# A change to a kernel

A Trainium2 kernel in Tile. Each change is traced through the code before it is run; then its result is given, and at the end why.

## The inputs

From the reference program:

~~~python
D_MODEL = 1024
BATCH = 1
SEQ = 128
DEPTH = 2
DEC_BATCH = 1
DEC_SEQ = 256
PAST_LEN = 128
GRID_W = 64
ROPE_THETA = 10000.0
EPS = 1e-6
Q_BLOCK = 128
N_MOD = 9
D_FF = 2816
DA_HEADS = 6
DA_QK = 32
DA_V = 2 * DA_QK
DA_WIDTH = DA_HEADS * DA_V
MLA_HEADS = 6
MLA_Q_RANK = 256
MLA_KV_RANK = 128
MLA_NOPE = 64
MLA_ROPE = 32
MLA_V = 64
MLA_WIDTH = MLA_HEADS * MLA_V
S5_WIDTH = D_MODEL - DA_WIDTH - MLA_WIDTH
S5_CH = 16
S5_GROUPS = S5_WIDTH // S5_CH
S5_STATE = 64
MIX_WIDTH = DA_WIDTH + MLA_WIDTH + S5_WIDTH
IN_SIZES = (DA_HEADS * 2 * DA_QK, DA_HEADS * 2 * DA_QK, DA_WIDTH, MLA_Q_RANK, MLA_KV_RANK, MLA_ROPE, S5_WIDTH)
IN_COLS = 3 * DA_WIDTH + MLA_Q_RANK + MLA_KV_RANK + MLA_ROPE + S5_WIDTH
kernel_name = 'hybrid_dit_diffattn_mla_s5_step'
F32 = jnp.float32
~~~

The reference program's inputs, by name, type and shape:

~~~text
x_prompt: float32 [1, 128, 1024]
x_sample: float32 [1, 256, 1024]
cache_diff_k: float32 [1, 2, 128, 6, 64]
cache_diff_v: float32 [1, 2, 128, 6, 64]
cache_mla_ckv: float32 [1, 2, 128, 128]
cache_mla_kpe: float32 [1, 2, 128, 32]
state_s5_re: float32 [1, 2, 2, 16, 64]
state_s5_im: float32 [1, 2, 2, 16, 64]
c: float32 [1, 1024]
c_ctx: float32 [1024]
w_ada: float32 [2, 1024, 9216]
b_ada: float32 [2, 9216]
norm_w: float32 [2, 3, 1024]
ffn_w_in: float32 [2, 2, 1024, 5632]
ffn_w_out: float32 [2, 2, 2816, 1024]
w_in: float32 [2, 1024, 1824]
diff_lambda: float32 [2, 4, 32]
diff_subln_w: float32 [2, 64]
mla_q_norm_w: float32 [2, 256]
mla_w_q_up: float32 [2, 256, 576]
mla_kv_norm_w: float32 [2, 128]
mla_w_kv_up: float32 [2, 128, 768]
s5_a_re: float32 [2, 2, 16, 64]
s5_a_im: float32 [2, 2, 16, 64]
s5_log_step: float32 [2, 2, 16]
s5_b_re: float32 [2, 2, 16, 64, 16]
s5_b_im: float32 [2, 2, 16, 64, 16]
s5_c_re: float32 [2, 2, 16, 16, 64]
s5_c_im: float32 [2, 2, 16, 16, 64]
s5_d: float32 [2, 16, 16]
s5_w_glu: float32 [2, 256, 256]
s5_b_glu: float32 [2, 256]
w_out: float32 [2, 1024, 1024]
final_norm_w: float32 [1024]
~~~

## The kernel

This version passes the check below. Parts that the changes do not touch are left out, as marked.

~~~python
# ... lines 1 to 5 stand in the diff
from concourse import mybir
from concourse._compat import with_exitstack
F32 = mybir.dt.float32
FR = mybir.dt.float32r
I32 = mybir.dt.int32
AF = mybir.ActivationFunctionType
ALU = mybir.AluOpType
AX = mybir.AxisListType
D = 1024
NS = 256
NP = 128
NT = NS + NP
DEPTH = 2
# ... lines 19 to 24 stand in the diff
GW = 64
NCH = NT // 8
RAWB, SPB = 3, 2
WIN_PAIRS = 7
DA_SCALE = 32 ** -0.5
MLA_SCALE = 96 ** -0.5
# ... lines 31 to 37 stand in the diff
    for name, n in spec:
        out[name] = (o, o + n)
# ... lines 40 to 43 left out
CO, NCONST = _offsets(_CONST)
def _layout(inp):
# ... lines 46 to 69 left out
    wc = np.moveaxis(perm_cols(np.moveaxis(w[:, 768:], 1, -1)), -1, 1)
# ... lines 71 to 117 left out
    ps = sn.transpose(1, 0, 2).reshape(NS, 32).T
    const = {
# ... lines 120 to 127 stand in the diff
    d['const'] = np.concatenate([const[n] for n, _ in _CONST], 1)
    return {k: np.ascontiguousarray(v, dtype=np.float32) for k, v in d.items()}
# ... lines 130 to 139 left out
def trunk(ctx, tc, I, O):
    nc = tc.nc
    V, S, G, T = nc.vector, nc.scalar, nc.gpsimd, nc.tensor
    cst = ctx.enter_context(tc.tile_pool(name="cst", bufs=1))
    wp = ctx.enter_context(tc.tile_pool(name="wp", bufs=3))
    sp = ctx.enter_context(tc.tile_pool(name="sp", bufs=1))
    dr = ctx.enter_context(tc.tile_pool(name="dr", bufs=2, space=bass.MemoryType.DRAM))
    psp = ctx.enter_context(tc.tile_pool(name="psp", bufs=7, space=bass.MemoryType.PSUM))
    def bank(name):
        return psp.tile([128, 512], F32, tag="P", name=name)
    sm = cst.tile([128, NSMALL], F32, name="sm")
    nc.scalar.dma_start(sm[:, :NEARLY], I['small'][:, :NEARLY])
    co = cst.tile([128, NCONST], F32, name="co")
    def SMV(n):
        return sm[:, SM[n][0]:SM[n][1]]
    ident = co[:, CO['ident'][0]:CO['ident'][1]]
    cosT = co[:, CO['cos'][0]:CO['cos'][1]].rearrange("p (t e) -> p t e", t=2)
    sinT = co[:, CO['sin'][0]:CO['sin'][1]].rearrange("p (t e) -> p t e", t=2)
    perm = co[:, CO['perm'][0]:CO['perm'][1]]
    cosF = co[:, CO['cosF'][0]:CO['cosF'][1]]
# ... lines 160 to 171 stand in the diff
        return (eng or V).tensor_tensor(out, a, b, op=op)
    def mul(out, a, b, eng=None):
        return tt(out, a, b, ALU.mult, eng)
    def add(out, a, b, eng=None):
        return tt(out, a, b, ALU.add, eng)
    def sub(out, a, b, eng=None):
        return tt(out, a, b, ALU.subtract, eng)
    def ts(out, a, s1, s2=None, op0=ALU.mult, op1=ALU.add):
        if s2 is None:
            V.tensor_scalar(out, a, s1, None, op0=op0)
        else:
            V.tensor_scalar(out, a, s1, s2, op0=op0, op1=op1)
    def stt(out, a, s, b, op0, op1):
# ... lines 185 to 205 stand in the diff
    fillers = []
    cur = {}
    prepset = set()
    first_steps = set()
    def fill(n=1):
        for _ in range(n):
            if fillers:
                fillers.pop(0)()
# ... lines 214 to 218 left out
    def ada_steps(l, g):
        w = 512 if g < 4 else 256
        units = 8 if g < 4 else 4
        st = {}
        def unit(u):
            raw = load(I['wada'][l, g * 8 + u])
            if u == 0:
                st['ps'] = psp.tile([128, 512], F32, tag="ada", name="adaps", bufs=1)
            ps = st['ps']
            for kk in range(8 // units):
                k = u * (8 // units) + kk
                for q in range(4):
                    c0 = kk * 1024 + q * w
                    T.matmul(ps[32 * q:32 * q + 32, 0:w], conds[:, k, :], raw[:, c0:c0 + w],
                             start=(k == 0), stop=(k == 7))
            if u == units - 1:
                ad = sp.tile([128, 512], F32, tag="ad", name="ad")
                act(ad[:, :w], ps[:, :w], AF.Copy)
                pt = bank("adapt")
                nch = w // 128
                for c in range(nch):
                    T.transpose(pt[:, c * 128:(c + 1) * 128], ad[:, c * 128:(c + 1) * 128], ident)
                b0 = g * 16
                pv = pt[:, 0:nch * 128].rearrange("p (c q x) -> p q c x", c=nch, q=4)[:, :, :, 0:2]
                ov = adaT[l][:, b0:b0 + 4 * nch, :].rearrange("p (q c) x -> p q c x", c=nch)
                bv = bada[:, l, b0:b0 + 4 * nch].rearrange("p (q c) -> p q c", c=nch)
                for q in range(4):
                    add(ov[:, q], pv[:, q], bv[:, q, :, None].broadcast_to([128, nch, 2]))
        return [lambda u=u: unit(u) for u in range(units)]
# ... lines 248 to 262 left out
    def new_h():
        return [[sp.tile([128, NT + 2], FR, tag=f"h{x}{k}", name=f"h{x}{k}") for k in range(NB)] for x in "hl"]
    class Norm:
        def __init__(self):
            self.acc = sp.tile([128, NT], F32, tag="acc", name="acc")
        def block(self, k):
            if k == 0:
                act(self.acc, xT[:, 0, :], AF.Square)
            else:
# ... lines 272 to 294 stand in the diff
        for _ in range(3):
            mul(a, x, y)
            stt(a, a, -0.5, y, ALU.mult, ALU.mult)
            z = tmp(n)
# ... lines 299 to 315 stand in the diff
            act(hh[:, a:b], xT[:, k, a:b], AF.Copy, scale=s[:, k, c:c + 1])
            stt(hl[:, a:b], xT[:, k, a:b], s[:, k, c:c + 1], hh[:, a:b], ALU.mult, ALU.subtract)
# ... lines 318 to 324 left out
    def open_ffn():
        cur['stack'] = ExitStack()
        cur['fp'] = cur['stack'].enter_context(tc.tile_pool(name="ffn", bufs=1, reuse_waits="tile"))
    def ffn(l, i, h, norm, gate, after, quiet=0, started=()):
        hh, hl = h
        fp = cur['fp']
        with cur['stack']:
# ... lines 332 to 336 left out
            def up_post(j, ps):
                q = [n for n, (a, c) in enumerate(QUARTERS) if a <= j < a + c][0]
                if q not in hq:
                    new_quarter(q)
# ... lines 341 to 347 stand in the diff
                for z in (1, 0):
                    V.tensor_copy(bb[:, z], ps[z][:, NT:NT + 2])
                    mul(t[:, z], ps[z][:, 0:NT], R)
                sl = fp.tile([128, NT], F32, tag="sl", name="sl", bufs=2)
                for c, a, b in CR:
                    act(sl[:, a:b], t[:, 1, a:b], AF.Silu, bias=bb[:, 1, c:c + 1])
                    stt(sl[:, a:b], t[:, 0, a:b], bb[:, 0, c:c + 1], sl[:, a:b], ALU.add, ALU.mult)
                act(dh[:, jj, :], sl, AF.Copy)
                st['last'] = sub(dl[:, jj, :], sl, dh[:, jj, :])
# ... lines 357 to 367 left out
            def up_first():
                ws = [up_weights(j) for j in range(1)]
                pss = [[bank("up"), bank("up")] for _ in range(1)]
                for k in range(NB):
                    for w, ps in zip(ws, pss):
# ... lines 373 to 380 stand in the diff
                raw = raw[:, :n * 256].rearrange("p (k z n) -> p k z n", k=n, z=2)
                ps = [bank("down"), bank("down")]
# ... lines 383 to 394 left out
            def fill_after():
                if fillers and fillers[0] in first_steps:
                    with tc.issue_after(st['last'].ins):
# ... lines 398 to 403 stand in the diff
                up_first()
# ... lines 405 to 453 left out
    lamv = cst.tile([128, 2], F32, name="lamv")
# ... lines 455 to 461 left out
    def s5_common(pool):
# ... lines 463 to 465 left out
        pr = pool.tile([128, 2, 2, 32], F32, tag="lamp", name="lamp")
        mul(pr, lv[:, :, 0::2, :], lv[:, :, 1::2, :])
        ein = tmp(36)
        V.tensor_reduce(ein[:, 32:36].rearrange("p (l x) -> p l x", l=2), pr, axis=AX.X, op=ALU.add)
        V.tensor_copy(ein[:, 0:32], SMV('lstep'))
# ... lines 471 to 479 stand in the diff
        vexp(e, x, 32)
# ... lines 481 to 489 left out
        for _ in range(2):
# ... lines 491 to 511 left out
    def s5_prep(l, s5p):
        P = {'pool': s5p}
# ... lines 514 to 556 left out
                P['O'] = s5p.tile([128, 2, 16, 9, 16], F32, tag="O", name="Otab")
# ... lines 558 to 655 left out
    def mixer(l, h, norm, P, s5stack, after, gate):
        oh, ol = [None], [None]
        with ExitStack() as ctx2:
            mp = ctx2.enter_context(tc.tile_pool(name="mix", bufs=1, reuse_waits="tile"))
            hh, hl = h
            kT = mp.tile([128, 3, 512], F32, tag="kT", name="kT")
# ... lines 662 to 667 stand in the diff
                n = 256 if u < WIN_PAIRS else 96
                raw = load(I['win'][l, :, 2048 * u:2048 * u + 8 * n], 8 * n)[:, :8 * n]
# ... lines 670 to 676 stand in the diff
                pss = [bank("pj") for _ in ws]
                order = [(k, z) for k in range(NB) for z in range(len(ws))]
                if not outer:
                    order.sort(key=lambda kz: kz[1])
# ... lines 681 to 697 stand in the diff
            def rope_f(dst, src, p=slice(0, 128)):
                ps = bank("rot")
                T.matmul(ps[p, 0:NS], perm[p, p], src, start=True, stop=True)
                a = t384("ra")
                mul(a[p, :NS], src, cosF[p])
                b = t384("rb")
                mul(b[p, :NS], ps[p, 0:NS], sinF[p])
                add(dst, a[p, :NS], b[p, :NS])
            def evac(ps):
                t, bb = scaled(ps)
                for c, lo_, hi_ in CR:
                    biased(t[:, lo_:hi_], t, bb, c)
# ... lines 710 to 717 stand in the diff
                return out
# ... lines 719 to 724 stand in the diff
                    T.transpose(pt[:, i * 128:(i + 1) * 128], t[:, i * 128:(i + 1) * 128], ident)
# ... lines 726 to 732 stand in the diff
                t, bb = scaled(ps)
                for c, lo_, hi_ in CR:
                    biased(uT[:, z, lo_:hi_], t, bb, c)
            vv = mp.tile([96, 8, 8, 16], F32, tag="vv", name="vv")
# ... lines 737 to 761 left out
                m = [mp.tile([128, 384], F32, tag="t384", name="s5m", bufs=8) for _ in range(4)]
# ... lines 763 to 769 left out
                h2 = mp.tile([128, 2, 384], F32, tag="t768", name="hst", bufs=4)
# ... lines 771 to 790 left out
            def s5_demod(d):
# ... lines 792 to 795 left out
                m = [mp.tile([128, 384], F32, tag="t384", name="s5m", bufs=8) for _ in range(4)]
# ... lines 797 to 803 left out
                for g2 in range(2):
# ... lines 805 to 807 left out
                    sub(f[1][:, :, so], mv[2][p, :, si], mv[3][p, :, si])
                    fr = F[p, :, d * 8:d * 8 + 8, g2, :]
# ... lines 810 to 830 stand in the diff
            for hf in range(2):
                pt = bank("ut")
# ... lines 833 to 848 left out
            p5 = product(5)
            v0, v1 = evac(p4[0]), evac(p4[1])
# ... lines 851 to 857 stand in the diff
            wg = mp.tile([128, 2, 256], F32, tag="wg", name="wg")
            nc.scalar.dma_start(wg, I['wsm'][l, :, 1920:2432].rearrange("p (k n) -> p k n", k=2))
            py = [bank("py"), bank("py")]
# ... lines 861 to 873 left out
            nc.gpsimd.dma_start(O['ndv'][l], vtm[:, 3])
# ... lines 875 to 928 stand in the diff
            def rope(dst, src, nh, t):
                a = t384("rsa").rearrange("p (h e) -> p h e", e=32)[:, 0:nh]
                b = t384("rsb").rearrange("p (h e) -> p h e", e=32)[:, 0:nh]
                mul(a, src, cosT[:, t, None, :].broadcast_to([128, nh, 32]))
                for x in range(2):
                    sv = src[:, :, 16 * x:16 * x + 16].rearrange("p n (h e) -> p n h e", h=2)
                    mul(b[:, :, 16 * x:16 * x + 16].rearrange("p n (h e) -> p n h e", h=2), sv[:, :, ::-1, :],
# ... lines 936 to 954 stand in the diff
                    T.transpose(pt[:, kt * 128:(kt + 1) * 128], w[:, kt * 128:(kt + 1) * 128], ident)
                S.copy(dst, pt[:, 0:nk * 128].rearrange("p (k n) -> p k n", k=nk))
# ... lines 957 to 966 left out
            def wtiles():
# ... lines 968 to 986 stand in the diff
                def __init__(self, b, h2, t, wt):
                    self.b, self.h2, self.t, self.wt = b, h2, t, wt
                    self.n, self.k0 = (384, 0) if t < 2 else (128, 384)
                def scores(self):
                    t, n = self.t, self.n
# ... lines 992 to 1004 stand in the diff
                    t = self.t
# ... lines 1006 to 1010 left out
            def mla_keys(b):
# ... lines 1012 to 1018 stand in the diff
            class MLA:
                def __init__(self, h_, t, wt):
                    self.h, self.t, self.wt = h_, t, wt
                    self.n, self.k0 = (384, 0) if t < 2 else (128, 384)
                def scores(self):
                    t, n = self.t, self.n
# ... lines 1025 to 1032 stand in the diff
                    t = self.t
                    wtrans(wT[:, :, t * 128:(t + 1) * 128] if t < 2 else wTp, self.w, self.n // 128)
                    if t == 2 and self.h % 2 == 1:
# ... lines 1036 to 1042 stand in the diff
            def mla_q(t):
# ... lines 1044 to 1067 stand in the diff
                for b in range(3):
                    wt = []
                    for h2 in range(2):
                        for t in range(3):
                            sq_.append((kind, b, h2, t, wt))
# ... lines 1073 to 1092 stand in the diff
                    f()
                if 0 <= i < len(units):
                    kind, b, h2, t, wt = units[i]
                    if t == 0:
                        wt.append(wtiles())
                    objs[i] = DA(b, h2, t, wt) if kind == 'da' else MLA(2 * b + h2, t, wt)
# ... lines 1099 to 1106 stand in the diff
                for z in range(2):
                    w = split(raw[:, :, z, :], 8, 128)
# ... lines 1109 to 1122 left out
    def open_s5(l):
        st = ExitStack()
        pool = st.enter_context(tc.tile_pool(name="s5", bufs=1, side="right", reuse_waits="tile"))
# ... lines 1126 to 1130 left out
    NF = 3
    xv = I['xT'].rearrange("p (k n) -> p k n", k=NB)
    def start(stp):
        norm, h = Norm(), new_h()
# ... lines 1135 to 1138 left out
        pss = [[bank("up"), bank("up")] for _ in range(NF)]
        nx = 0
        for k in range(NB):
            while nx < min(NB, k + 1 + k // 2):
                nc.sync.dma_start(xT[:, nx], xv[:, nx])
                norm.block(nx)
                nx += 1
# ... lines 1146 to 1152 stand in the diff
                    q = 32 * (2 * z + kk % 2)
                    T.matmul(ps[q:q + 32, 0:128], conds[:, kk, :], raw[:, 256 * kk + 128 * z:256 * kk + 128 * z + 128],
# ... lines 1155 to 1174 left out
    with tc.tile_pool(name="start", bufs=1, side="right", reuse_waits="tile") as stp:
        norm, h, pss = start(stp)
    nc.scalar.dma_start(co[:, 128:], I['const'][:, 128:])
    s5stack, P, prep = open_s5(0)
    def inter(a, b):
        out = []
        while a or b:
            if a:
                out.append(a.pop(0))
# ... lines 1184 to 1193 stand in the diff
            if k == 0:
                nx['n'] = Norm()
# ... lines 1196 to 1198 left out
            def f(k):
                if k == 0:
                    nx['n'] = Norm()
                    nx['s'], nx['sh'] = mods(l2, i2)
                    nx['h'] = new_h()
                nx['n'].block(k)
                ffn_h_block(nx['h'], nx['s'], nx['sh'], k)
            return f
# ... lines 1207 to 1223 stand in the diff
        if not last:
            h = nx['h']
    R = norm.rstd(keep=False)
# ... lines 1227 to 1231 left out
_NAMES = ('xT', 'wada', 'wfi', 'wfo', 'win', 'wout', 'wsm', 's5', 'small', 'lam', 'kc', 'vc', 'ckvc', 'kpec', 'const')
# ... lines 1233 to 1237 left out
    ins = {n: nc.dram_tensor(f"in_{n}", arrays[n].shape, F32, kind="ExternalInput").ap() for n in _NAMES}
# ... lines 1239 to 1243 left out
~~~

## The check

Each version is built for the chip and then run in the instruction-level simulator with its race detector on. The run must end, and the outputs must be finite and agree with the reference within bounds. A version can fail by a data race, a semaphore race, a deadlock, NaN or inf, wrong values, a read of memory that it has not written, or a refusal by the build. The simulator fills memory that was never written with NaN and refuses most reads of bytes that still belong to an earlier tile. Tile gives a tile its slot at its first write; tiles of one tag take their slots in the order in which the code first writes them, while other ready work may be reordered; a deadlock over slots is found when the kernel is built.

## Change 1, to the kernel above

~~~diff
--- before.py
+++ after.py
@@ -1,5 +1,5 @@
 import math
-from contextlib import ExitStack
+from contextlib import ExitStack, nullcontext
 import numpy as np
 import concourse.bass as bass
 import concourse.tile as tile
@@ -19,6 +19,9 @@
 NB = D // 128
 DFF = 2816
 NJ = DFF // 128
+ORDER = 'd' * 12 + 'dm' * 6 + 'm' * 12
+PF = (3, 8)
+GS = (5, 7, 9, 11)
 QUARTERS = ((0, 6), (6, 6), (12, 5), (17, 5))
 HEADS = 6
 EPS = 1e-6
@@ -31,7 +34,7 @@
 _SMALL = (('cond', 16), ('sel', 4), ('b_ada', 144), ('nw', 48),
           ('a_re', 32), ('a_im', 32), ('lstep', 32), ('h0', 64),
           ('fnw', 8), ('qnw', 4), ('kvnw', 2), ('subln', 2), ('bglu', 4), ('d', 4))
-_CONST = (('ident', 128), ('cos', 64), ('sin', 64), ('mask16', 16), ('hsum', 32), ('hsel', 128),
+_CONST = (('ident', 128), ('cos', 64), ('sin', 64), ('mask16', 16), ('hsum', 2),
           ('perm', 128), ('cosF', 256), ('sinF', 256))
 def _offsets(spec):
     out, o = {}, 0
@@ -120,8 +123,7 @@
         'ident': np.eye(128, dtype=np.float32), 'cos': cs.reshape(128, 64),
         'sin': sn.reshape(128, 64),
         'mask16': (p[:, None] % 16 == np.arange(16)[None]).astype(np.float32),
-        'hsum': (p[:, None] // 64 == np.arange(32)[None]).astype(np.float32) / np.float32(64),
-        'hsel': (p[None] // 64 == p[:, None] % 32).astype(np.float32),
+        'hsum': (p[:, None] // 64 == np.arange(2)[None]).astype(np.float32) / np.float32(64),
         'perm': (p[:, None] == (p[None] ^ 8)).astype(np.float32),
         'cosF': np.concatenate([pc] * 4, 0), 'sinF': np.concatenate([ps] * 4, 0),
     }
@@ -160,12 +162,11 @@
     sinF = co[:, CO['sinF'][0]:CO['sinF'][1]]
     mask16 = co[:, CO['mask16'][0]:CO['mask16'][1]]
     hsum = co[:, CO['hsum'][0]:CO['hsum'][1]]
-    hsel = co[:, CO['hsel'][0]:CO['hsel'][1]]
     ones = cst.tile([128, 1], F32, name="ones")
     V.memset(ones, 1.0 / D)
-    lsum = cst.tile([128, 2, 32], F32, name="lsum")
-    V.memset(lsum[:, 0], 1.0 / 128)
-    V.memset(lsum[:, 1], 1.0 / 256)
+    lsum = cst.tile([128, 2], F32, name="lsum")
+    V.memset(lsum[:, 0:1], 1.0 / 128)
+    V.memset(lsum[:, 1:2], 1.0 / 256)
     epst = cst.tile([128, 1], F32, name="epst")
     V.memset(epst, EPS)
     def tt(out, a, b, op, eng=None):
@@ -185,21 +186,23 @@
         V.scalar_tensor_tensor(out, a, s, b, op0=op0, op1=op1)
     def act(out, a, f, **k):
         S.activation(out, a, f, **k)
+    marks = []
     def mm3(out, whi, wlo, xhi, xlo, first, last):
         T.matmul(out, whi, xhi, start=first, stop=False)
         T.matmul(out, whi, xlo, start=False, stop=False)
-        T.matmul(out, wlo, xhi, start=False, stop=last)
+        marks.append(T.matmul(out, wlo, xhi, start=False, stop=last).ins)
     def load(src, n=2048):
         raw = wp.tile([128, 2048], F32, tag="raw", name="raw", bufs=RAWB)
-        nc.sync.dma_start(raw[:, :n], src)
+        with tc.issue_after(cur.pop('dma')) if 'dma' in cur else nullcontext():
+            nc.sync.dma_start(raw[:, :n], src)
         return raw
-    def split(view, k, n):
+    def split(view, k, n, eng=None):
         hi = wp.tile([128, 1024], FR, tag="whi", name="whi", bufs=SPB)
         lo = wp.tile([128, 1024], FR, tag="wlo", name="wlo", bufs=SPB)
         h = hi[:, :k * n].rearrange("p (k n) -> p k n", k=k)
         l = lo[:, :k * n].rearrange("p (k n) -> p k n", k=k)
         act(h, view, AF.Copy)
-        sub(l, view, h)
+        sub(l, view, h, eng)
         return h, l
     def tmp(n, dt=F32):
         return sp.tile([128, n], dt, tag="tiny", name="tiny", bufs=12)
@@ -272,23 +275,28 @@
                 sq = sp.tile([128, NT], F32, tag="sq", name="sq", bufs=2)
                 act(sq, xT[:, k, :], AF.Square)
                 add(self.acc, self.acc, sq)
-        def rstd(self, keep=True):
-            pm = bank("pm")
-            for t in range(3):
-                T.matmul(pm[:, t:t + 1], self.acc[:, 128 * t:128 * t + 128], ones, start=True, stop=True)
-            r = rsqrt_small(pm[:, 0:3], 3)
-            pr = bank("pr")
-            for t in range(3):
-                T.matmul(pr[:, 128 * t:128 * t + 128], r[:, t:t + 1].broadcast_to([128, 128]), ident,
-                         start=True, stop=True)
+        def rstd(self, a=None, b=None, keep=True):
+            ps = bank("pr")
+            pm = ps[:, NT:NT + 3]
+            with tc.issue_after(a) if a else nullcontext():
+                for t in range(3):
+                    T.matmul(pm[:, t:t + 1], self.acc[:, 128 * t:128 * t + 128], ones, start=True, stop=True)
+            r = rsqrt_small(pm, 3)
+            with tc.issue_after(b) if b else nullcontext():
+                for t in range(3):
+                    T.matmul(ps[:, 128 * t:128 * t + 128], r[:, t:t + 1].broadcast_to([128, 128]), ident,
+                             start=True, stop=True)
             if not keep:
-                return pr[:, :NT]
+                return ps[:, :NT]
             R = sp.tile([128, NT], F32, tag="R", name="R", bufs=2)
-            act(R, pr[:, :NT], AF.Copy)
+            act(R, ps[:, :NT], AF.Copy)
             return R
-    def rsqrt_small(v, n):
+    def rsqrt_small(v, n, e=None):
         x, i, y, a = tmp(n), tmp(n, I32), tmp(n, I32), tmp(n)
-        ts(x, v, EPS, None, ALU.add)
+        if e is None:
+            ts(x, v, EPS, None, ALU.add)
+        else:
+            stt(x, e, EPS, v, ALU.mult, ALU.add)
         ts(i, x.bitcast(I32), 1, None, ALU.logical_shift_right)
         ts(y, i, -1, 0x5f3759df)
         y = y.bitcast(F32)
@@ -299,17 +307,6 @@
             stt(z, a, 1.5, y, ALU.add, ALU.mult)
             y = z
         return y
-    def rsqrt(v, tag, p=128):
-        n = v.shape[-1]
-        a = sp.tile([128, n], F32, tag="sq", name="rs_a", bufs=2)[:p]
-        act(a, v, AF.Sqrt, bias=epst[:p])
-        r = sp.tile([128, n], F32, tag="sq", name="rs_r", bufs=2)[:p]
-        V.reciprocal(r, a)
-        stt(a, v, EPS, r, ALU.add, ALU.mult)
-        stt(a, a, -0.5, r, ALU.mult, ALU.mult)
-        out = sp.tile([128, n], F32, tag=tag, name="rs_out", bufs=2)[:p]
-        stt(out, a, 1.5, r, ALU.add, ALU.mult)
-        return out
     def ffn_h_block(h, s, sh, k):
         hh, hl = h[0][k], h[1][k]
         for c, a, b in CR:
@@ -341,7 +338,7 @@
                 dh, dl = hq[q]
                 jj = j - QUARTERS[q][0]
                 if 'R' not in st:
-                    st['R'] = norm.rstd()
+                    st['R'] = norm.rstd(*pins)
                 R = st['R']
                 bb = fp.tile([128, 2, 2], F32, tag="bb", name="bb", bufs=2)
                 t = fp.tile([128, 2, NT], F32, tag="t", name="t")
@@ -373,8 +370,8 @@
                         for z in range(2):
                             mm3(ps[z][:, :NT + 2], w[z][0][:, k, :], w[z][1][:, k, :], hh[k], hl[k],
                                 k == 0, k == NB - 1)
-                for j in range(1):
-                    up_post(j, pss[j])
+                pins[:] = marks[-8], marks[-1]
+                up_post(0, pss[0])
             def down(q, m2):
                 j0, n = QUARTERS[q]
                 raw = load(I['wfo'][l, i, m2, :, j0 * 256:(j0 + n) * 256], n * 256)
@@ -398,6 +395,7 @@
                         fill()
                 else:
                     fill()
+            pins = [marks[-20], marks[-1]] if started else [None] * 2
             for j, ps in enumerate(started):
                 up_post(j, ps)
             if not started:
@@ -471,9 +469,9 @@
         eo = tmp(36)
         vexp(eo, ein, 36)
         le = eo[:, 32:36].rearrange("p (l x) -> p l x", l=2)
-        sub(lamv, le[:, :, 0], le[:, :, 1])
+        sub(lamv, le[:, :, 1], le[:, :, 0])
         for l in range(2):
-            ts(lamv[:, l:l + 1], lamv[:, l:l + 1], 0.8 - 0.6 * math.exp(-0.3 * l), None, ALU.add)
+            ts(lamv[:, l:l + 1], lamv[:, l:l + 1], 0.6 * math.exp(-0.3 * l) - 0.8, None, ALU.add)
         x, th, e, c, s_ = tmp(32), tmp(32), tmp(32), tmp(32), tmp(32)
         mul(x, SMV('a_re'), eo[:, 0:32])
         mul(th, SMV('a_im'), eo[:, 0:32])
@@ -662,6 +660,8 @@
             nc.gpsimd.dma_start(kT[:, :, 256:384], I['kc'][l].rearrange("p (b n) -> p b n", b=3))
             vtm = mp.tile([128, 4, 384], F32, tag="vtm", name="vtm")
             nc.gpsimd.dma_start(vtm[:, 2], I['vc'][l])
+            dqk = ([], [])
+            DW, DQ = nc.scalar, nc.sync
             qT = mp.tile([128, 3, NT], F32, tag="qT", name="qT")
             st = {}
             def weights(u):
@@ -670,7 +670,7 @@
                 raw = raw.rearrange("p (k n) -> p k n", k=8)
                 if u == WIN_PAIRS:
                     return [split(raw, 8, 96)]
-                return [split(raw[:, :, 128 * z:128 * z + 128], 8, 128) for z in range(2)]
+                return [split(raw[:, :, 128 * z:128 * z + 128], 8, 128, G if 2 * u + z in GS else None) for z in range(2)]
             def product(u, outer=False):
                 m = 128 if u < WIN_PAIRS else 96
                 ws = weights(u)
@@ -681,17 +681,21 @@
                 for k, z in order:
                     w = ws[z]
                     mm3(pss[z][:m, :NT + 2], w[0][:, k, :], w[1][:, k, :], hh[k], hl[k], k == 0, k == 7)
+                if PF[0] <= u < PF[1]:
+                    fill()
                 return pss
-            def scaled(ps, p=slice(0, 128)):
-                if 'R' not in st:
-                    st['R'] = norm.rstd()
+            def scaled(ps, p=slice(0, 128), f=None):
                 bb = mp.tile([128, 2], F32, tag="bb", name="bb", bufs=3)
-                V.tensor_copy(bb[p], ps[p, NT:NT + 2])
                 t = t384("pjt")
-                mul(t[p], ps[p, :NT], st['R'][p])
+                if f is None:
+                    V.tensor_copy(bb[p], ps[p, NT:NT + 2])
+                    mul(t[p], ps[p, :NT], st['R'][p])
+                else:
+                    ts(bb[p], ps[p, NT:NT + 2], f)
+                    stt(t[p], ps[p, :NT], f, st['R'][p], ALU.mult, ALU.mult)
                 return t, bb
             def t384(name):
-                return mp.tile([128, 384], F32, tag="t384", name=name, bufs=8)
+                return mp.tile([128, 384], F32, tag="t384", name=name, bufs=7)
             def biased(dst, t, bb, c, p=slice(0, 128)):
                 _, a, b = CR[c]
                 act(dst, t[p, a:b], AF.Identity, bias=bb[p, c:c + 1])
@@ -710,8 +714,8 @@
                 return t
             def qk_evac(pss, b):
                 out = []
-                for ps, dst in zip(pss, (qT[:, b, NS:NT], kT[:, b, NT:512])):
-                    t, bb = scaled(ps)
+                for ps, dst, f in zip(pss, (qT[:, b, NS:NT], kT[:, b, NT:512]), (DA_SCALE, None)):
+                    t, bb = scaled(ps, f=f)
                     biased(t[:, 0:NS], t, bb, 0)
                     biased(dst, t, bb, 1)
                     out.append(t)
@@ -719,6 +723,14 @@
             def qk_rope(ts_, b):
                 rope_f(qT[:, b, 0:NS], ts_[0][:, 0:NS])
                 rope_f(kT[:, b, 0:NS], ts_[1][:, 0:NS])
+                for x, (t, n) in enumerate(((qT, NT), (kT, 512))):
+                    sg = mp.tile([128, 2, n], FR, tag=("t768", "vv")[x], name="stg", bufs=(4, 1)[x])
+                    act(sg[:, 0], t[:, b, :n], AF.Copy)
+                    sub(sg[:, 1], t[:, b, :n], sg[:, 0])
+                    dt = dr.tile([2, 32, 4, n], F32, tag=f"dqk{x}", name="dqk", bufs=3)
+                    for z in range(2):
+                        DW.dma_start(dt[z].rearrange("r i n -> i r n"), sg[:, z].bitcast(F32))
+                    dqk[x].append(dt)
             def v_block(t, b):
                 pt = bank("vtp")
                 for i in range(3):
@@ -726,7 +738,7 @@
                 act(vtm[:, 0:2, b * 128:(b + 1) * 128], pt[:, 0:256].rearrange("p (t n) -> p t n", t=2), AF.Copy)
                 act(vtm[:, 3, b * 128:(b + 1) * 128], pt[:, 256:384], AF.Copy)
             p0 = product(0, True)
-            st['R'] = norm.rstd()
+            st['R'] = norm.rstd(marks[-10], marks[-1])
             p1 = product(1)
             uT = mp.tile([128, 2, NT], F32, tag="t768", name="uT", bufs=4)
             for z, ps in enumerate(p0):
@@ -810,21 +822,34 @@
                     V.tensor_copy(fr[:, :, :, nh], P['h0'][p, :, d * 8:d * 8 + 8])
                     if nz is not None:
                         V.memset(fr[:, :, :, nz], 0.0)
-            def norm_blocks(tiles, sums, w, dsts):
-                ps = bank("nps")
-                for i, grp in enumerate(tiles):
-                    for j, t in enumerate(grp):
-                        sq = t384("nsq")
-                        act(sq, t, AF.Square)
-                        T.matmul(ps[32 * i:32 * i + 32, :NT], sums[i], sq, start=(j == 0), stop=(j == len(grp) - 1))
-                n = 32 * len(tiles)
-                r = rsqrt(ps[:n, :NT], "R", n)
-                for i, grp in enumerate(tiles):
-                    pr = bank("npr")
-                    T.matmul(pr[:, :NT], hsel[32 * i:32 * i + 32], r[32 * i:32 * i + 32], start=True, stop=True)
-                    for t, wc, ds_ in zip(grp, w[i], dsts[i]):
+            def norm_stats(tiles, sums, e=None):
+                ps = [bank("npr") for _ in tiles]
+                pm, c = ps[0][:, NT:512], 0
+                for grp, sv in zip(tiles, sums):
+                    n = sv.shape[-1]
+                    sqs = []
+                    for t in grp:
+                        sqs.append(t384("nsq"))
+                        act(sqs[-1], t, AF.Square)
+                    for i in range(3):
+                        for j, sq in enumerate(sqs):
+                            T.matmul(pm[:, c + n * i:c + n * i + n], sq[:, 128 * i:128 * i + 128], sv,
+                                     start=(j == 0), stop=(j == len(grp) - 1))
+                    c += 3 * n
+                return tiles, ps, rsqrt_small(pm[:, :c], c, e)
+            def norm_apply(stats, w, dsts):
+                tiles, ps, r = stats
+                n = r.shape[-1] // (3 * len(tiles))
+                m = 128 // n
+                for g, grp in enumerate(tiles):
+                    for i in range(3):
+                        for z in range(n):
+                            c = (3 * g + i) * n + z
+                            T.matmul(ps[g][m * z:m * z + m, 128 * i:128 * i + 128],
+                                     r[:, c:c + 1].broadcast_to([128, m]), ident, start=True, stop=True)
+                    for t, wc, ds_ in zip(grp, w[g], dsts[g]):
                         for (a, b), dst in ds_:
-                            stt(dst, t[:, a:b], wc, pr[:, a:b], ALU.mult, ALU.mult)
+                            stt(dst, t[:, a:b], wc, ps[g][:, a:b], ALU.mult, ALU.mult)
             p2 = product(2)
             t1 = qk_evac(p1, 0)
             U = mp.tile([128, 8, 96], F32, tag="t768", name="U", bufs=4)
@@ -851,7 +876,6 @@
             qk_rope(t3, 2)
             nc.gpsimd.dma_start(O['ndk'][l].rearrange("p (b n) -> p b n", b=3), kT[:, :, NT:512])
             s5_demod(1)
-            p6 = product(6)
             v2, t = evac(p5[0]), evac(p5[1])
             v_block(v0, 0)
             v_block(v1, 1)
@@ -875,54 +899,73 @@
             ckT = mp.tile([128, 512], F32, tag="ckT", name="ckT")
             nc.gpsimd.dma_start(ckT[:, 256:384], I['ckvc'][l])
             ckv = t
-            p7 = product(7)
-            yg = mp.tile([128, 8, 8, 16], F32, tag="vv", name="yg")
-            for a in range(2):
-                act(yg.rearrange("p t g c -> p g t c")[:, 4 * a:4 * a + 4],
-                    py[a].rearrange("p (g t c) -> p g t c", g=4, t=8), AF.Gelu_apprx_tanh)
+            s5stack.close()
+            ap = ctx2.enter_context(tc.tile_pool(name="att", bufs=1, side="right", reuse_waits="tile"))
+            def part(u, z, h, st_={}):
+                m = 128 if u < WIN_PAIRS else 96
+                if (z, h) == (0, 0):
+                    n = 2 * m if u < WIN_PAIRS else m
+                    raw = load(I['win'][l, :, 2048 * u:2048 * u + 8 * n], 8 * n)[:, :8 * n]
+                    st_[u] = raw.rearrange("p (k n) -> p k n", k=8), [], []
+                raw, ws, pss = st_[u]
+                if h == 0:
+                    ws.append(split(raw[:, :, 128 * z:128 * z + m], 8, m, G if 2 * u + z in GS else None))
+                    pss.append(bank("pj"))
+                for k in range(4 * h, 4 * h + 4):
+                    mm3(pss[z][:m, :NT + 2], ws[z][0][:, k, :], ws[z][1][:, k, :], hh[k], hl[k], k == 0, k == 7)
+                return pss
             yT = mp.tile([128, 2, NT], F32, tag="t768", name="yT", bufs=4)
-            for hf in range(2):
-                pt = bank("ytp")
-                for t in range(4):
-                    T.transpose(pt[:, t * 128:(t + 1) * 128], yg[:, 4 * hf + t].rearrange("p g c -> p (g c)"), ident)
-                src = pt.rearrange("p (t g n) -> p g n t", t=4, g=2)[:, :, 0:48, :]
-                for g2 in range(2):
-                    V.tensor_copy(yT[:, g2].rearrange("p (n t) -> p n t", t=8)[:, :, 4 * hf:4 * hf + 4], src[:, g2])
+            def s5_y():
+                yg = mp.tile([128, 8, 8, 16], F32, tag="vv", name="yg")
+                for a in range(2):
+                    act(yg.rearrange("p t g c -> p g t c")[:, 4 * a:4 * a + 4],
+                        py[a].rearrange("p (g t c) -> p g t c", g=4, t=8), AF.Gelu_apprx_tanh)
+                for hf in range(2):
+                    pt = bank("ytp")
+                    for t in range(4):
+                        T.transpose(pt[:, t * 128:(t + 1) * 128], yg[:, 4 * hf + t].rearrange("p g c -> p (g c)"),
+                                    ident)
+                    src = pt.rearrange("p (t g n) -> p g n t", t=4, g=2)[:, :, 0:48, :]
+                    for g2 in range(2):
+                        V.tensor_copy(yT[:, g2].rearrange("p (n t) -> p n t", t=8)[:, :, 4 * hf:4 * hf + 4], src[:, g2])
             cT = mp.tile([128, 2, NT], F32, tag="cT", name="cT")
-            qn = SMV('qnw')
-            for z in range(2):
-                t, bb = scaled(p6[z])
+            late = {}
+            def cq_out(z):
+                t, bb = scaled(late['p6'][z])
                 for c, a, b in CR:
                     biased(cT[:, z, a:b], t, bb, c)
-            split_t = ((0, NS), (NS, NT))
-            norm_blocks([[ckv], [cT[:, 0], cT[:, 1]]], [lsum[:, 0], lsum[:, 1]],
-                        [[SMV('kvnw')[:, l:l + 1]], [qn[:, 2 * l + z:2 * l + z + 1] for z in range(2)]],
-                        [[list(zip(split_t, (ckT[:, 0:NS], ckT[:, 384:512])))],
-                         [[((0, NT), cT[:, z])] for z in range(2)]])
-            nc.gpsimd.dma_start(O['nckv'][l], ckT[:, 384:512])
-            oh[0], ol[0] = new_h()
+            def lat_stats():
+                late['n'] = norm_stats([[ckv], [cT[:, 0], cT[:, 1]]], [lsum[:, 0:1], lsum[:, 1:2]])
             def out_block(b, src):
                 act(oh[0][b][:, :NT], src, AF.Copy)
                 sub(ol[0][b][:, :NT], src, oh[0][b][:, :NT])
-            pg = [bank("pglu"), bank("pglu")]
-            bg = SMV('bglu')
-            for z in range(2):
-                for k in range(2):
-                    T.matmul(pg[z][:, :NT], wg[:, k, z * 128:z * 128 + 128], yT[:, k], start=(k == 0), stop=(k == 1))
-                sg = mp.tile([128, NT], F32, tag="t384", name="sg", bufs=8)
-                act(sg, pg[z][:, :NT], AF.Sigmoid, bias=bg[:, 2 * l + z:2 * l + z + 1])
-                mul(sg, sg, yT[:, z])
-                out_block(6 + z, sg)
+            def glu():
+                oh[0], ol[0] = new_h()
+                bg = SMV('bglu')
+                for z in range(2):
+                    pg = bank("pglu")
+                    for k in range(2):
+                        T.matmul(pg[:, :NT], wg[:, k, z * 128:z * 128 + 128], yT[:, k], start=(k == 0), stop=(k == 1))
+                    sg = t384("sg")
+                    act(sg, pg[:, :NT], AF.Sigmoid, bias=bg[:, 2 * l + z:2 * l + z + 1])
+                    mul(sg, sg, yT[:, z])
+                    out_block(6 + z, sg)
+            def lat_norm():
+                qn = SMV('qnw')
+                split_t = ((0, NS), (NS, NT))
+                norm_apply(late['n'], [[SMV('kvnw')[:, l:l + 1]], [qn[:, 2 * l + z:2 * l + z + 1] for z in range(2)]],
+                           [[list(zip(split_t, (ckT[:, 0:NS], ckT[:, 384:512])))],
+                            [[((0, NT), cT[:, z])] for z in range(2)]])
+                nc.gpsimd.dma_start(O['nckv'][l], ckT[:, 384:512])
             kpT = mp.tile([96, 512], F32, tag="kpT", name="kpT")
             nc.gpsimd.dma_start(kpT[64:96, 256:384], I['kpec'][l])
-            p = slice(64, 96)
-            t, bb = scaled(p7[0], p)
-            biased(t[p, 0:NS], t, bb, 0, p)
-            biased(kpT[p, 384:512], t, bb, 1, p)
-            rope_f(kpT[p, 0:NS], t[p, 0:NS], p)
-            nc.gpsimd.dma_start(O['nkpe'][l], kpT[p, 384:512])
-            s5stack.close()
-            ap = ctx2.enter_context(tc.tile_pool(name="att", bufs=1, side="right", reuse_waits="tile"))
+            def kpe():
+                p = slice(64, 96)
+                t, bb = scaled(late['p7'][0], p)
+                biased(t[p, 0:NS], t, bb, 0, p)
+                biased(kpT[p, 384:512], t, bb, 1, p)
+                rope_f(kpT[p, 0:NS], t[p, 0:NS], p)
+                nc.gpsimd.dma_start(O['nkpe'][l], kpT[p, 384:512])
             wsm = ap.tile([128, 768], F32, tag="wsm", name="wsm")
             nc.scalar.dma_start(wsm, I['wsm'][l, :, 1152:1920])
             wk, wv = wsm[:, 0:384], wsm[:, 384:768]
@@ -936,19 +979,15 @@
                         sinT[:, t, 16 * x:16 * x + 16].rearrange("p (h e) -> p h e", h=2)[:, None]
                         .broadcast_to([128, nh, 2, 8]))
                 add(dst, a, b)
-            def softmax(scs, n):
-                w = len(scs)
-                nm = ap.tile([128, 2], F32, tag="nm", name="nm", bufs=6)
-                su = ap.tile([128, 2], F32, tag="su", name="su", bufs=6)
-                r = ap.tile([128, 2], F32, tag="rsu", name="rsu", bufs=6)
-                es = []
-                for c in range(w):
-                    V.tensor_reduce(nm[:, c:c + 1], scs[c], axis=AX.X, op=ALU.max, negate=True)
-                    e = t384("e")[:, :n]
-                    act(e, scs[c], AF.Exp, bias=nm[:, c:c + 1], accum_out=su[:, c:c + 1])
-                    es.append(e)
-                V.reciprocal(r[:, :w], su[:, :w])
-                return es, r
+            def one(name):
+                return ap.tile([128, 1], F32, tag=name, name=name, bufs=6)
+            def expmax(sc, n, su):
+                nm = one("nm")
+                V.tensor_reduce(nm, sc, axis=AX.X, op=ALU.max, negate=True)
+                e = t384("e")[:, :n]
+                act(e, sc, AF.Exp, bias=nm, accum_out=su)
+                return e
+            su0 = ap.tile([128, 18], F32, tag="su0", name="su0")
             def wtrans(dst, w, nk):
                 pt = bank("wtp")
                 for kt in range(nk):
@@ -968,19 +1007,23 @@
                 return (mp.tile([128, 3, 256], F32, tag="t768", name="wT", bufs=4),
                         ap.tile([128, 1, 128], F32, tag="wTp", name="wTp", bufs=4))
             oT = qT
+            MSC = V
             sw = ap.tile([128, 1], F32, tag="sw", name="sw")
             ts(sw, SMV('subln')[:, l:l + 1], 1.0 - (0.8 - 0.6 * math.exp(-0.3 * l)))
-            kbds = {}
-            def da_keys(b):
-                kbd = ap.tile([128, 4, 512], F32, tag="kbd", name="kbd", bufs=2)
-                kbds[b] = kbd
-                G.memset(kbd, 0.0)
-                for i in range(4):
-                    p = slice(32 * i, 32 * i + 32)
-                    ts(kbd[p, i, :], kT[p, b, :], DA_SCALE)
+            qks = {}
+            def da_keys(b, h2):
+                qks[b, h2] = []
+                for x, n, one_, two in ((0, NT, 0, 32), (1, 512, 64, 0)):
+                    qk = ap.tile([96, 2 * n], FR, tag=f"qk{x}", name="qk", bufs=3)
+                    src = dqk[x][b][0, :, 2 * h2:2 * h2 + 2, :].rearrange("r i n -> r (i n)")
+                    DQ.dma_start(qk[two:two + 64].bitcast(F32),
+                                 bass.AP(tensor=src.tensor, offset=src.offset, ap=[[0, 2]] + [list(q) for q in src.ap]))
+                    DQ.dma_start(qk[one_:one_ + 32].bitcast(F32), dqk[x][b][1, :, 2 * h2:2 * h2 + 2, :].rearrange("r i n -> r (i n)"))
+                    qks[b, h2].append(qk.rearrange("p (c n) -> p c n", c=2))
             def da_out():
-                norm_blocks([[oT[:, b]] for b in range(3)], [hsum] * 3, [[sw]] * 3,
-                            [[[((0, NT), oT[:, b])]] for b in range(3)])
+                mul(su0, su0, su0)
+                st_ = norm_stats([[oT[:, b]] for b in range(3)], [hsum] * 3, su0)
+                norm_apply(st_, [[sw]] * 3, [[[((0, NT), oT[:, b])]] for b in range(3)])
                 for b in range(3):
                     out_block(b, oT[:, b])
             class DA:
@@ -992,13 +1035,18 @@
                     scs = []
                     for c in range(2):
                         sc = bank("sc")[:, :n]
-                        T.matmul(sc, qT[:, self.b, t * 128:(t + 1) * 128],
-                                 kbds[self.b][:, 2 * self.h2 + c, self.k0:self.k0 + n], start=True, stop=True)
+                        qs, ks = qks[self.b, self.h2]
+                        T.matmul(sc, qs[:, c, t * 128:(t + 1) * 128], ks[:, c, self.k0:self.k0 + n],
+                                 start=True, stop=True)
                         scs.append(sc)
-                    (e0, e1), r = softmax(scs, n)
-                    mul(r[:, 1:2], r[:, 1:2], lamv[:, l:l + 1])
-                    ts(e1, e1, r[:, 1:2])
-                    stt(e0, e0, r[:, 0:1], e1, ALU.mult, ALU.subtract)
+                    i = (3 * self.b + t) * 2 + self.h2
+                    su1, r = one("su"), one("rsu")
+                    e0 = expmax(scs[0], n, su0[:, i:i + 1])
+                    e1 = expmax(scs[1], n, su1)
+                    V.reciprocal(r, su1)
+                    mul(r, r, su0[:, i:i + 1])
+                    mul(r, r, lamv[:, l:l + 1])
+                    stt(e0, e1, r, e0, ALU.mult, ALU.add)
                     self.w = e0
                 def finish(self):
                     wT, wTp = self.wt[self.h2]
@@ -1012,7 +1060,7 @@
                 pk = bank("pk")
                 T.matmul(pk, wk[:, 128 * b:128 * b + 128], ckT, start=True, stop=True)
                 for h2 in range(2):
-                    k_ = ap.tile([96, 512], F32, tag="kTh", name="kTh", bufs=3)
+                    k_ = ap.tile([96, 512], F32, tag="kTh", name="kTh", bufs=2)
                     (S.copy if h2 else V.tensor_copy)(k_[0:64], pk[64 * h2:64 * h2 + 64])
                     G.tensor_copy(k_[64:96], kpT[64:96])
                     kTs[2 * b + h2] = k_
@@ -1025,8 +1073,10 @@
                     sc = bank("sc")[:, :n]
                     T.matmul(sc, qT2[:, self.h, t * 128:(t + 1) * 128], kTs[self.h][:, self.k0:self.k0 + n],
                              start=True, stop=True)
-                    (e,), r = softmax([sc], n)
-                    ts(e, e, r[:, 0:1])
+                    su, r = one("su"), one("rsu")
+                    e = expmax(sc, n, su)
+                    V.reciprocal(r, su)
+                    MSC.tensor_scalar(e, e, r, None, op0=ALU.mult)
                     self.w = e
                 def finish(self):
                     wT, wTp = self.wt[self.h % 2]
@@ -1036,7 +1086,6 @@
                         b = self.h // 2
                         po = pv(vt2, b, [w[0] for w in self.wt], [w[1] for w in self.wt])
                         out_block(3 + b, po[:, :NT])
-            qt2 = ap.tile([128, 3, 576], F32, tag="qt", name="qt2")
             vt2 = ap.tile([128, 4, 384], F32, tag="vt2", name="vt2")
             qT2 = ap.tile([96, 6, NT], F32, tag="qT2", name="qT2")
             wqb = []
@@ -1044,24 +1093,27 @@
                 if not wqb:
                     wqb.append(load(I['wsm'][l, :, 0:1152], 1152)[:, :1152].rearrange("p (k n) -> p k n", k=2))
                 wq = wqb[0]
+                qt2 = ap.tile([128, 576], F32, tag="qt", name="qt2", bufs=2)
                 for z in range(2):
                     pq = bank("pq")
                     for k in range(2):
                         T.matmul(pq[:, 0:288], cT[:, k, t * 128:(t + 1) * 128], wq[:, k, 288 * z:288 * z + 288],
                                  start=(k == 0), stop=(k == 1))
-                    act(qt2[:, t, 288 * z:288 * z + 288], pq[:, 0:288], AF.Copy)
+                    act(qt2[:, 288 * z:288 * z + 288], pq[:, 0:288], AF.Copy)
                 if t < 2:
-                    pev = qt2[:, t].rearrange("p (h e) -> p h e", e=96)[:, :, 64:96]
+                    pev = qt2.rearrange("p (h e) -> p h e", e=96)[:, :, 64:96]
                     rope(pev, pev, 6, t)
+                for z in range(2):
+                    pt = bank("qt2p")
+                    for h_ in range(3):
+                        T.transpose(pt[:96, h_ * 128:(h_ + 1) * 128], qt2[:, (3 * z + h_) * 96:(3 * z + h_) * 96 + 96],
+                                    ident)
+                    act(qT2[:, 3 * z:3 * z + 3, t * 128:(t + 1) * 128],
+                        pt[:96, :NT].rearrange("p (h n) -> p h n", h=3), AF.Copy, scale=MLA_SCALE)
             def mla_v(t):
                 pt = bank("vt2p")
                 T.matmul(pt[:, :384], ckT[:, t * 128:(t + 1) * 128], wv, start=True, stop=True)
                 S.copy(vt2[:, t], pt[:, :384])
-            def mla_qT(h_):
-                pt = bank("qt2p")
-                for t in range(3):
-                    T.transpose(pt[:96, t * 128:(t + 1) * 128], qt2[:, t, h_ * 96:h_ * 96 + 96], ident)
-                act(qT2[:, h_], pt[:96, :NT], AF.Copy, scale=MLA_SCALE)
             seqs = []
             for kind in ('da', 'mla'):
                 sq_ = []
@@ -1073,20 +1125,36 @@
                 seqs.append(sq_)
             units = []
             da, mla = seqs
-            units = da[:6]
-            for i in range(12):
-                units += [mla[i], da[6 + i]]
-            units += mla[12:]
+            units = []
+            da, mla = list(da), list(mla)
+            for c in ORDER:
+                units.append((da if c == 'd' else mla).pop(0))
+            LEAD, LOOK, QLEAD = 2, 3, 4
             pre = {}
-            early = ([lambda t=t: mla_q(t) for t in range(3)] + [lambda t=t: mla_v(t) for t in range(4)] +
-                     [lambda h_=h_: mla_qT(h_) for h_ in range(6)])
+            early = ([lambda t=t: mla_q(t) for t in range(3)] + [lambda t=t: mla_v(t) for t in range(4)])
+            def put(i, *fs):
+                pre.setdefault(i, []).extend(fs)
+            def run(n, u, z, h):
+                return lambda: late.__setitem__(n, part(u, z, h))
+            put(0, run('p6', 6, 0, 0), s5_y)
+            put(1, run('p6', 6, 0, 1))
+            put(2, run('p6', 6, 1, 0), lambda: cq_out(0))
+            put(3, run('p6', 6, 1, 1))
+            put(4, run('p7', 7, 0, 0), lambda: cq_out(1), lat_stats)
+            put(5, run('p7', 7, 0, 1), kpe)
+            put(6, glu)
+            put(7, lat_norm)
             for i, f in enumerate(early):
-                pre.setdefault(i, []).append(f)
+                put(8 + i, f)
             for i, (kind, b, h2, t, wt) in enumerate(units):
-                if t == 0 and h2 == 0:
-                    pre.setdefault(i, []).append(lambda b=b, f=da_keys if kind == 'da' else mla_keys: f(b))
-            LEAD, LOOK = 2, 3
-            pre.setdefault(30 + LOOK + LEAD, []).append(da_out)
+                if t == 0 and kind == 'da':
+                    pre.setdefault(max(0, i - QLEAD), []).append(lambda b=b, h2=h2: da_keys(b, h2))
+                if t == 0 and h2 == 0 and kind == 'mla':
+                    pre.setdefault(i, []).append(lambda b=b: mla_keys(b))
+            last_da = max(i for i, u in enumerate(units) if u[0] == 'da')
+            pre.setdefault(last_da + LOOK + LEAD + 1, []).append(da_out)
+            nfill = len(fillers)
+            F0, F1 = 0, 36
             objs = {}
             for i in range(-LEAD, len(units) + LOOK):
                 for f in pre.get(i + LEAD, []):
@@ -1099,8 +1167,8 @@
                     objs[i].scores()
                 if 0 <= i - LOOK:
                     objs.pop(i - LOOK).finish()
-                if i >= 0:
-                    fill()
+                if F0 <= i < F1:
+                    fill((i + 1 - F0) * nfill // (F1 - F0) - (i - F0) * nfill // (F1 - F0))
             for m2 in range(4):
                 raw = load(I['wout'][l, m2]).rearrange("p (k z n) -> p k z n", k=8, z=2)
                 ps = [bank("pout"), bank("pout")]
@@ -1146,7 +1214,7 @@
             raw = stp.tile([128, 2048], F32, tag="araw", name="araw", bufs=4)
             nc.sync.dma_start(raw, I['wada'][0, k])
             wr = stp.tile([128, NF, 256], F32, tag="wr", name="wr", bufs=4)
-            nc.sync.dma_start(wr, I['wfi'][0, 0, 0:NF, :, 256 * k:256 * k + 256].rearrange("j p n -> p j n"))
+            cur['dma'] = nc.sync.dma_start(wr, I['wfi'][0, 0, 0:NF, :, 256 * k:256 * k + 256].rearrange("j p n -> p j n")).ins
             ps = psp.tile([128, 512], F32, tag="ada", name="adaps", bufs=1)
             for kk in range(8):
                 for z in range(2):
@@ -1184,10 +1252,15 @@
             if b:
                 out.append(b.pop(0))
         return out
-    fillers += ada_steps(0, 1) + inter(ada_steps(0, 2), prep)
+    def both(f, g):
+        return lambda: (f(), g())
+    SKIP = 0
+    g1 = ada_steps(0, 1)
+    fillers += g1[:SKIP] + [both(f, g) for f, g in zip(g1[SKIP:], prep)] + inter(ada_steps(0, 2), prep[8 - SKIP:])
     def drain(n):
         while len(fillers) > n:
             fill()
+    N1, N2 = 8, 24
     for l in range(DEPTH):
         nx = {}
         def after_last(k):
@@ -1207,17 +1280,19 @@
         last = l + 1 == DEPTH
         if l:
             open_ffn()
+            fillers += a1[N2:]
         ffn(l, 0, h, norm, lazily(lambda: gates(l, 0)), after_h(l, 1), 0, () if l else pss)
         if l == 0:
             fillers += ada_steps(0, 3) + ada_steps(0, 4)
-            if not last:
-                fillers += ada_steps(1, 0) + ada_steps(1, 1) + ada_steps(1, 2)
+            a1 = ada_steps(1, 0) + ada_steps(1, 1) + ada_steps(1, 2)
+            fillers += a1[:N1]
         else:
             fillers += ada_steps(1, 3) + ada_steps(1, 4)
         mixer(l, nx['h'], nx['n'], P, s5stack, after_h(l, 2), lazily(lambda: gates(l, 1)))
         if not last:
             s5stack, P, prep = open_s5(l + 1)
-            fillers += prep
+            mid = a1[N1:N2]
+            fillers += [both(f, g) for f, g in zip(mid, prep)] + mid[len(prep):] + prep[len(mid):]
         open_ffn()
         ffn(l, 1, nx['h'], nx['n'], lazily(lambda: gates(l, 2)), after_last if last else after_h(l + 1, 0), 4)
         norm = nx['n']
~~~

### Trace

1. Hunks in order.
- Imports, `ORDER`, `PF`, `GS`; `hsum` shrinks to 2 columns, `hsel` goes, `lsum` becomes [128, 2].
- `mm3` records `marks`; `load` can issue after `cur['dma']`; `split` can run on GpSimd.
- `rstd` uses one "P" bank; `rsqrt_small` gains `e`; `rsqrt` goes; `pins` added in `ffn`.
- `lamv` changes sign.
- `scaled` gains `f`; `t384` goes to `bufs=7`.
- `qk_rope` stages hi/lo copies through tags "t768" and "vv" into DRAM tags `dqk0`, `dqk1`.
- `norm_blocks` becomes `norm_stats` and `norm_apply`.
- Products 6 and 7, gelu, glu and kpe move into the attention loop; pool "att" opens earlier.
- `expmax`, `su0`, and `da_keys` loading FR tiles `qk0`, `qk1`; DA and MLA bodies change.
- `kTh` 3 to 2 bufs; `qt2` becomes per-`t`; unit and filler schedules change.

2. Does every "t384" allocation agree on `bufs`? The helper now reads `mp.tile([128, 384], F32, tag="t384", name=name, bufs=7)`. Two lines outside every hunk still read `m = [mp.tile([128, 384], F32, tag="t384", name="s5m", bufs=8) for _ in range(4)]`: one between lines 761 and 763, one in `s5_demod`. Both use pool `mp`. Before the change the helper, both `s5m` lines and `sg` all said 8. The diff rewrote `sg` as `t384("sg")` but left both `s5m` lines. Other shared tags are kept equal: every "t768" site says `bufs=4`, the new `stg` included, and "vv" gets 1 through `(4, 1)[x]`, the pool default.

3. Order in which that is met. In layer 0, `scaled(ps)` for `p0` calls `t384("pjt")`, so the tag is first declared with 7. The `s5m` lines execute later in the same `mixer` trace, since `s5_demod(1)` is called unconditionally, and declare 8. A tag owns one set of slots, and these printed lines give it two counts. The Trainium skill does not say how the builder treats this. The contradiction itself is certain, arises while the kernel is traced, and depends on no schedule.

4. `rstd` in one bank. `pm = ps[:, 384:387]` is written by three single matmuls, each `start=True, stop=True`. `rsqrt_small` reads `pm`, and the broadcasts then write columns 0:384. The Trainium skill, PSUM — Partial Sum Buffer, states that a first matmul clears the written-bits over the bank and leaves the data. No group stays open, so all three columns survive. Pins: `marks[-8]` after `up_first` is k=4, z=0 of 16 marks, on TensorE. The `pm` matmuls need only `acc`, and the broadcasts follow `marks[-1]`, so no cycle forms. The lines of `start` that supply 20 marks are left out.

5. `norm_stats` groups. For the latent norm, group 0 writes columns c=0,1,2. Group 1 writes columns 3,4,5, with j=0 starting and j=1 accumulating before the next i. Matmuls run in program order on TensorE, so each pair closes before the next start. For `da_out`, n=2 and the column is 6b+2i+h, 18 in total. `su0` is indexed `(3*b+t)*2+h2` = 6b+2t+h2, which matches. In `norm_apply`, n = 18//9 = 2 and m = 64. Outputs start at partitions 0 and 64, and `lhsT` is [128, 64]. All 18 `su0` columns are written by DA units 0 to 23; `da_out` is at pre 29, i=27, after the last DA finish at i=26.

6. DA arithmetic. The old weight is e0/s0 − λ·e1/s1. The new one is e0 + r·e1 with r = s0/s1·(−λ), since `lamv` is le1 − le0 − λ_init. That is s0 times the old weight. The norm uses v + EPS·s0², which equals s0²·(v_old + EPS), so s0 cancels. `DA_SCALE` moves to q and to its bias through `ts(bb, ..., f)`; `kT`, which feeds `ndk`, stays unscaled.

7. Packed operands. q: partitions 32:96 hold hi twice and 0:32 hold lo. k: 0:64 hold hi twice and 64:96 hold lo. The contraction gives lo·hi + hi·hi + hi·lo over 96 partitions, all written. Partition 32i+r is stored at `dt[z][r, i]`, and the read of i = 2h2, 2h2+1 matches the old `kbd` slot `2*h2+c`. Both DMA sides are bitcast to F32, so no cast is asked of the HWDGE queues. The zero step is on the source; the Trainium skill, DMA: Bandwidth & Descriptors, allows a repeated source. `kT[:, b, 256:384]` is loaded by DMA before staging. `qT` is overwritten as `oT` only after it has been staged.

8. Slots of `qk0`, `qk1` (3 each). DA units with t=0 stand at 0, 3, 6, 9, 12 and 18, so loads go to pre 0, 0, 2, 5, 8, 14. The fourth load is traced at i=3, after unit 2 scored at i=2 and freed the first slot. The fifth is at i=6, after unit 5. `kTh` with 2: MLA t=0, h2=0 units stand at 13, 24 and 30. At pre 24 (i=22) head 1 still scores at unit 23. The copy `S.copy(k_[0:64], ...)` into head 1's slot is first written behind later-traced readers. The ScalarE and GpSimd copies wait there, while unit 23's matmul needs only TensorE and a bank. Progress depends on the scheduler passing other ready work, which it may do; a slot deadlock remains possible.

9. Tag "vv" with one slot: `vv`, then three k stagings, then `yg`. The first staging waits for the last read of `vv`; the lines that read `vv` are left out. PSUM "P" (7) at i=−2 holds `py` ×2, `pj` and `ytp`. Later `npr` ×2 are held from i=2 to i=5 beside `pj`, `rot`, `pglu` and two `sc` banks, which reaches 7 at the peak and frees as consumers run. "t384" at 7 holds `ckv` until i=5, up to four `w` tiles, `e1`, and two `nsq`. That is 8 wanted at i=2. The transposes in unit 0's finish need only a bank, so they can release one.

10. `s5stack.close()` now precedes `s5_y`, which reads `py` and `mp` tiles and nothing from the s5 pool; `glu` reads `wg` and `yT`, also from `mp`. Space: `kbd` at 16 KiB goes, `qk0` 9 KiB and `qk1` 12 KiB arrive, `kTh` saves 2 KiB and `qt` about 2.25 KiB. The total cannot be formed. Fillers: `a1[:8]`, `a1[8:24]`, and an empty `a1[24:]`; the code that drains them before `mods` is left out. The GpSimd `sub` writes an FR tile from SBUF operands only.

11. Weighing. The arithmetic, the layouts and the PSUM groups close in steps 4 to 7. First in order, and present on every schedule, is tag "t384" declared with 7 and with 8 in one pool. Second is a possible slot deadlock on `kTh`, "vv", "t384" or "P". Third is the hand-built four-dimensional DMA pattern. If the count mismatch is tolerated, a pass is plausible. The forecast is a refusal at build time over the conflicting `bufs`.

Verdict before the run: the build refuses it (chance of passing: 35 in 100).

### Result

The version was refused by the build.

~~~text
AssertionError: In a pool, same tags must have the same bufs, align_bytes and offset, but bufs 8 != 7 or align_bytes 32 != 32 or offset None != None for t384
  line 1316, in kernel: trunk(tc, ins, outs)
  line 1291, in trunk: mixer(l, nx['h'], nx['n'], P, s5stack, after_h(l, 2), lazily(lambda: gates(l, 1)))
  line 862, in mixer: s5_scan(0, s5_in(0))
  line 774, in s5_scan: m = [mp.tile([128, 384], F32, tag="t384", name="s5m", bufs=8) for _ in range(4)]
~~~

## Trying a fix

Step 2 found this fault. The message's `bufs 8 != 7` for t384 sets the `s5m` line in `s5_scan` against the helper's 7; align_bytes and offset agree. `s5_demod` holds the same 8. While the three places share the tag, a repair needs one count at all of them; raising the helper restores it for every caller.

~~~diff
--- before.py
+++ after.py
@@ -696,5 +696,5 @@
                 return t, bb
             def t384(name):
-                return mp.tile([128, 384], F32, tag="t384", name=name, bufs=7)
+                return mp.tile([128, 384], F32, tag="t384", name=name, bufs=8)
             def biased(dst, t, bb, c, p=slice(0, 128)):
                 _, a, b = CR[c]
~~~

All printed "t384" sites then say 8, and an eighth slot eases the demand counted in step 9. It costs 1536 bytes per partition in `mp`. The tables and `lsum` give back about 832 bytes, while "att" grows by about 864, so its peak lies near the old one. That near-tie in space, and slot order on `kTh`, "vv" and "P", are the risks left; a pass is somewhat more likely than not. Chance of passing: 62 in 100.

The patched version passed the check.

The run confirms that one count of 8 at all three places builds and passes; nothing was run on a chip. The patch cures the fault and gives up the cut of "t384" to seven slots, 1536 bytes per partition. Setting both `s5m` lines to 7 is another mend, not run. The forecast's "eases the demand counted in step 9" leans on a false count: `lat_stats` wants 5 slots there, not 8.

## Why change 1 failed

Within one pool, all tiles of a tag must declare the same `bufs`, and likewise the same `align_bytes` and offset; the rule comes from the message, and here only `bufs` differed. Both `s5m` lines also stand in the kernel before the change. They were safe there because the helper and the `sg` allocation declared the same count as they did.

On a chip. The build refuses this version, so no program exists and nothing reaches a chip.

The trace in hindsight. Step 2 decided it by setting the helper's 7 against the untouched `s5m` lines; step 3 gave the order, though the refusal itself was inferred.

Step 5 is false at "DA units 0 to 23; `da_out` is at pre 29, i=27, after the last DA finish at i=26": `ORDER` puts the last DA unit at 22, so `da_out` is at pre 28, i=26, after the last DA finish at i=25; the order it claims still holds. Step 7 says "Both DMA sides are bitcast to F32": only the FR side is, since the DRAM tile is declared F32; its conclusion that no cast is asked holds. Step 9 is false at "That is 8 wanted at i=2": four `w` tiles are first live at i=3, and `lat_stats` runs before unit 2 scores, so `ckv`, two `w` and two `nsq` make 5. Step 9 is also false at "`npr` ×2 are held from i=2 to i=5": `norm_stats` writes only `ps[0]`, and the second bank gets its slot at its first write, in `norm_apply` at i=5. Step 11 calls the hand-built DMA pattern four-dimensional; it is `[0, 2]` in front of the two dimensions of `r (i n)`, three in all.

Steps 4, 9 and 10 rested partly on left-out lines. The patched version keeps `kTh` at 2, "vv" at one slot, "P" at 7 and the `da_keys` pattern, and it passed, so those doubts did not come true. Seven slots for "t384" were not run.

To carry over. When a change alters `bufs`, `align_bytes` or the offset at one `tile()` call, search the pool for every other call with the same tag, including lines outside the diff. The builder refuses a tag whose calls in one pool disagree on any of the three.
